# Renaming of the pooling reciprocal-count tile, a trimmed helper signature in the projection phase, and the placement of the semaphore table merge in the combine phase

A Trainium2 kernel in raw Bass, reviewed for correctness before it was run.

## The reference

~~~python
import math
import jax, jax.numpy as jnp
from jax import lax
import numpy as np
D_MODEL = 1024
BATCH = 1
SEQ = 512
DEPTH = 1
F32 = jnp.float32
EPS = 1e-6
NEG_INF = -1e30
N_BRANCH = 4
BRANCH_W = D_MODEL // 2
HEAD_DIM = 64
Q_BLOCK = 128
DA_HEADS = BRANCH_W // (2 * HEAD_DIM)
CONV_W = 3
POOL_WINDOWS = (2, 4, 8, 16)
N_POOL = len(POOL_WINDOWS)
POOL_GROUP = BRANCH_W // N_POOL
SW_WINDOW = 128
SW_Q_HEADS = BRANCH_W // HEAD_DIM
SW_KV_HEADS = 2
SW_REP = SW_Q_HEADS // SW_KV_HEADS
PEER_HEADS = 8
PEER_NKEYS = 128
PEER_EXPERTS = PEER_NKEYS * PEER_NKEYS
PEER_DKEY = 256
PEER_TOPK = 16
PEER_CHUNK = 128
COL_SIZES = (
    DA_HEADS * 2 * HEAD_DIM, DA_HEADS * 2 * HEAD_DIM, DA_HEADS * 2 * HEAD_DIM,
    BRANCH_W, BRANCH_W, BRANCH_W,
    BRANCH_W,
    SW_Q_HEADS * HEAD_DIM, SW_KV_HEADS * HEAD_DIM, SW_KV_HEADS * HEAD_DIM,
    N_BRANCH * D_MODEL,
)
IN_COLS = sum(COL_SIZES)
SPLIT_POINTS = tuple(int(v) for v in np.cumsum(COL_SIZES)[:-1])
kernel_name = 'hybrid_gated_parallel_mixers_peer'
def rmsnorm(x, g):
    xf = x.astype(F32)
    y = xf * lax.rsqrt(jnp.mean(xf * xf, axis=-1, keepdims=True) + EPS)
    return (y * g.astype(F32)).astype(x.dtype)
def diff_attention(q, k, v, lam_q1, lam_k1, lam_q2, lam_k2, g_subln, lam_init):
    Bn, S = q.shape[0], q.shape[1]
    lam = (jnp.exp(jnp.sum(lam_q1.astype(F32) * lam_k1.astype(F32)))
           - jnp.exp(jnp.sum(lam_q2.astype(F32) * lam_k2.astype(F32))) + lam_init)
    scale = HEAD_DIM ** -0.5
    outs = []
    for i in range(S // Q_BLOCK):
        q0 = i * Q_BLOCK
        kend = q0 + Q_BLOCK
        s = jnp.einsum('bqhcd,bkhcd->bhcqk', q[:, q0:kend], k[:, :kend]).astype(F32) * scale
        causal = jnp.arange(kend)[None, :] <= (q0 + jnp.arange(Q_BLOCK))[:, None]
        p = jax.nn.softmax(jnp.where(causal, s, NEG_INF), axis=-1)
        attn = p[:, :, 0] - lam * p[:, :, 1]
        outs.append(jnp.einsum('bhqk,bkhe->bqhe', attn.astype(v.dtype), v[:, :kend]))
    o = jnp.concatenate(outs, axis=1)
    o = rmsnorm(o, g_subln) * (1.0 - lam_init)
    return o.reshape(Bn, S, DA_HEADS * 2 * HEAD_DIM)
def short_conv_mixer(gate_b, gate_c, xt, conv_w):
    S = xt.shape[1]
    z = gate_c * xt
    zp = jnp.pad(z, ((0, 0), (CONV_W - 1, 0), (0, 0)))
    y = sum(conv_w[j] * zp[:, j:j + S] for j in range(CONV_W))
    return gate_b * y
def multiscale_pool(z, w_pool, pool_scale):
    Bn, S, _ = z.shape
    zg = z.astype(F32).reshape(Bn, S, N_POOL, POOL_GROUP)
    cs = jnp.cumsum(zg, axis=1)
    pos1 = jnp.arange(1, S + 1)
    means = []
    for gi, w in enumerate(POOL_WINDOWS):
        cp = jnp.pad(cs[:, :, gi], ((0, 0), (w, 0), (0, 0)))
        win_sum = cp[:, w:] - cp[:, :S]
        count = jnp.minimum(pos1, w).astype(F32)
        means.append(win_sum / count[None, :, None])
    d = jnp.stack(means, axis=2) - zg
    y = jnp.einsum('bsgc,gce->bsge', d, w_pool.astype(F32))
    return (y.reshape(Bn, S, BRANCH_W) * pool_scale.astype(F32)).astype(z.dtype)
def sliding_window_sink_attention(q, k, v, sinks):
    Bn, S = q.shape[0], q.shape[1]
    nb = S // Q_BLOCK
    qb = q.reshape(Bn, nb, Q_BLOCK, SW_KV_HEADS, SW_REP, HEAD_DIM)
    def with_prev(t):
        t = t.reshape(Bn, nb, Q_BLOCK, SW_KV_HEADS, HEAD_DIM)
        prev = jnp.pad(t, ((0, 0), (1, 0), (0, 0), (0, 0), (0, 0)))[:, :nb]
        return jnp.concatenate([prev, t], axis=2)
    kk, vv = with_prev(k), with_prev(v)
    s = jnp.einsum('bnqgrd,bnkgd->bngrqk', qb, kk).astype(F32) * (HEAD_DIM ** -0.5)
    qi = jnp.arange(Q_BLOCK)[:, None]
    kj = jnp.arange(2 * Q_BLOCK)[None, :]
    rel = qi + Q_BLOCK - kj
    band = (rel >= 0) & (rel < SW_WINDOW)
    valid = band[None] & ((jnp.arange(nb)[:, None, None] > 0) | (kj >= Q_BLOCK)[None])
    s = jnp.where(valid[None, :, None, None], s, NEG_INF)
    sink = sinks.astype(F32).reshape(SW_KV_HEADS, SW_REP)[None, None, :, :, None, None]
    sink = jnp.broadcast_to(sink, s.shape[:-1] + (1,))
    p = jax.nn.softmax(jnp.concatenate([s, sink], axis=-1), axis=-1)[..., :-1]
    o = jnp.einsum('bngrqk,bnkgd->bnqgrd', p.astype(v.dtype), vv)
    return o.reshape(Bn, S, SW_Q_HEADS * HEAD_DIM)
def peer_ffn(h, w_q, sub_keys, u_experts, v_experts):
    Bn, S, D = h.shape
    T = Bn * S
    ht = h.reshape(T, D)
    q = (ht @ w_q).reshape(T, PEER_HEADS, 2, PEER_DKEY // 2)
    s = jnp.einsum('thpd,pnd->thpn', q, sub_keys).astype(F32)
    top_s, top_i = lax.top_k(s, PEER_TOPK)
    cand_s = (top_s[:, :, 0, :, None] + top_s[:, :, 1, None, :]).reshape(T, PEER_HEADS, -1)
    cand_i = (top_i[:, :, 0, :, None] * PEER_NKEYS + top_i[:, :, 1, None, :]).reshape(T, PEER_HEADS, -1)
    best_s, best_pos = lax.top_k(cand_s, PEER_TOPK)
    idx = jnp.take_along_axis(cand_i, best_pos, axis=-1)
    g = jax.nn.softmax(best_s, axis=-1)
    nchunk = T // PEER_CHUNK
    def expert_chunk(args):
        xc, ic, gc = args
        act = jax.nn.gelu(jnp.einsum('cd,chkd->chk', xc, u_experts[ic]).astype(F32), approximate=False)
        wgt = (gc * act).astype(xc.dtype)
        return jnp.einsum('chk,chkd->cd', wgt, v_experts[ic])
    out = lax.map(expert_chunk, (ht.reshape(nchunk, PEER_CHUNK, D),
                                 idx.reshape(nchunk, PEER_CHUNK, PEER_HEADS, PEER_TOPK),
                                 g.reshape(nchunk, PEER_CHUNK, PEER_HEADS, PEER_TOPK)))
    return out.reshape(Bn, S, D)
def hybrid_layer(x, mod, g_norm1, w_in, lam_q1, lam_k1, lam_q2, lam_k2, g_subln, conv_w,
                 w_pool, pool_scale, sinks, w_branch, w_o, g_norm2, w_q, sub_keys,
                 u_experts, v_experts, lam_init):
    Bn, S, _ = x.shape
    shift1, scale1, gate1, shift2, scale2, gate2 = [m[:, None, :] for m in jnp.split(mod, 6, axis=-1)]
    h = rmsnorm(x, g_norm1) * (1.0 + scale1) + shift1
    aq, ak, av, bb, bc, bx, cz, dq, dk, dv, gl = jnp.split(h @ w_in, SPLIT_POINTS, axis=-1)
    ya = diff_attention(aq.reshape(Bn, S, DA_HEADS, 2, HEAD_DIM),
                        ak.reshape(Bn, S, DA_HEADS, 2, HEAD_DIM),
                        av.reshape(Bn, S, DA_HEADS, 2 * HEAD_DIM),
                        lam_q1, lam_k1, lam_q2, lam_k2, g_subln, lam_init)
    yb = short_conv_mixer(bb, bc, bx, conv_w)
    yc = multiscale_pool(cz, w_pool, pool_scale)
    yd = sliding_window_sink_attention(dq.reshape(Bn, S, SW_Q_HEADS, HEAD_DIM),
                                       dk.reshape(Bn, S, SW_KV_HEADS, HEAD_DIM),
                                       dv.reshape(Bn, S, SW_KV_HEADS, HEAD_DIM), sinks)
    branches = jnp.einsum('bsgc,gcd->bsgd', jnp.stack([ya, yb, yc, yd], axis=2), w_branch)
    gates = jax.nn.sigmoid(gl.reshape(Bn, S, N_BRANCH, D_MODEL))
    mixed = jnp.sum(gates * branches, axis=2) @ w_o
    x = x + gate1 * mixed
    h2 = rmsnorm(x, g_norm2) * (1.0 + scale2) + shift2
    return x + gate2 * peer_ffn(h2, w_q, sub_keys, u_experts, v_experts)
def setup_inputs(seed: int = 0) -> dict:
    key = jax.random.key(seed)
    ks = jax.random.split(key, 24)
    L, D = DEPTH, D_MODEL
    def nrm(k, shape, scale):
        return jax.random.normal(k, shape, F32) * scale
    return {
        'x': nrm(ks[0], (BATCH, SEQ, D), 1.0),
        'c': nrm(ks[1], (BATCH, D), 1.0),
        'w_ada': nrm(ks[2], (L, D, 6 * D), 0.5 * D ** -0.5),
        'b_ada': nrm(ks[3], (L, 6 * D), 0.01),
        'g_norm1': 1.0 + nrm(ks[4], (L, D), 0.02),
        'w_in': nrm(ks[5], (L, D, IN_COLS), D ** -0.5),
        'lam_q1': nrm(ks[6], (L, HEAD_DIM), 0.1),
        'lam_k1': nrm(ks[7], (L, HEAD_DIM), 0.1),
        'lam_q2': nrm(ks[8], (L, HEAD_DIM), 0.1),
        'lam_k2': nrm(ks[9], (L, HEAD_DIM), 0.1),
        'g_subln': 1.0 + nrm(ks[10], (L, 2 * HEAD_DIM), 0.02),
        'conv_w': nrm(ks[11], (L, CONV_W, BRANCH_W), CONV_W ** -0.5),
        'w_pool': nrm(ks[12], (L, N_POOL, POOL_GROUP, POOL_GROUP), POOL_GROUP ** -0.5),
        'pool_scale': 1.0 + nrm(ks[13], (L, BRANCH_W), 0.1),
        'sinks': nrm(ks[14], (L, SW_Q_HEADS), 1.0),
        'w_branch': nrm(ks[15], (L, N_BRANCH, BRANCH_W, D), BRANCH_W ** -0.5),
        'w_o': nrm(ks[16], (L, D, D), D ** -0.5),
        'g_norm2': 1.0 + nrm(ks[17], (L, D), 0.02),
        'w_q': nrm(ks[18], (L, D, PEER_HEADS * PEER_DKEY), D ** -0.5),
        'sub_keys': nrm(ks[19], (L, 2, PEER_NKEYS, PEER_DKEY // 2), (PEER_DKEY // 2) ** -0.5),
        'u_experts': nrm(ks[20], (L, PEER_EXPERTS, D), D ** -0.5),
        'v_experts': nrm(ks[21], (L, PEER_EXPERTS, D), 1.0),
        'g_final': 1.0 + nrm(ks[22], (D,), 0.02),
    }
def reference(x, c, w_ada, b_ada, g_norm1, w_in, lam_q1, lam_k1, lam_q2, lam_k2, g_subln,
              conv_w, w_pool, pool_scale, sinks, w_branch, w_o, g_norm2, w_q, sub_keys,
              u_experts, v_experts, g_final):
    c_act = jax.nn.silu(c)
    for l in range(DEPTH):
        mod = c_act @ w_ada[l] + b_ada[l]
        lam_init = 0.8 - 0.6 * math.exp(-0.3 * l)
        x = hybrid_layer(x, mod, g_norm1[l], w_in[l], lam_q1[l], lam_k1[l], lam_q2[l], lam_k2[l],
                         g_subln[l], conv_w[l], w_pool[l], pool_scale[l], sinks[l], w_branch[l],
                         w_o[l], g_norm2[l], w_q[l], sub_keys[l], u_experts[l], v_experts[l],
                         lam_init)
    return rmsnorm(x, g_final)
_drawn_inputs = setup_inputs
def setup_inputs(seed=0):
    import zlib
    import numpy as np
    out = dict(_drawn_inputs(seed))
    spreads = {}
    factors = {'g_norm1': 3.394,
     'lam_q1': 64.0,
     'lam_k1': 18.167,
     'lam_q2': 3.318,
     'lam_k2': 200.0,
     'g_subln': 45.376,
     'sinks': 57.88,
     'g_final': 22.689,
     'pool_scale': 7.864,
     'g_norm2': 8.0,
     'w_q': 2.998,
     'sub_keys': 2.97,
     'u_experts': 3.328,
     'v_experts': 2.986}
    for name, (base, spread) in spreads.items():
        noise = np.random.default_rng([zlib.crc32(name.encode()), seed]).standard_normal(out[name].shape)
        drawn = base * np.exp(spread * noise) if base else spread * noise
        out[name] = __import__('jax').numpy.asarray(drawn.astype(out[name].dtype))
    for name, factor in factors.items():
        out[name] = (out[name] * factor).astype(out[name].dtype)
    return out
~~~

## The kernel before

This version passed the check below.

Parts that the change does not touch are left out, as marked.

~~~python
from contextlib import ExitStack
import concourse.bass as bass
from concourse import mybir
P = 128
F32 = mybir.dt.float32
F32R = mybir.dt.float32r
BF16 = mybir.dt.bfloat16
U32 = mybir.dt.uint32
ALU = mybir.AluOpType
ACT = mybir.ActivationFunctionType
AX = mybir.AxisListType
EPS = 1e-6
NEG = -1e30
FLT_MAX = 3.4028234663852886e38
DOWN = 2.0 ** -60
UP = 2.0 ** -30
O_BOUND = 2.0 ** 66
SQ_DOWN = 2.0 ** -16
LAM_INIT = 0.2
D = 1024
S = 512
TT = S // P
KD = D // P
BW = 256
HALF = D // 2
CB = HALF // P
NBR = 4
HD = 64
HA = 4
IN_COLS = 8448
MIX_BLOCKS = 17
GATE_BLOCKS = 16
ADA_BLOCKS = 6 * D // BW
PH = 8
NK = 128
TOPK = 16
NE = NK * NK
V_C, V_ADA, V_G1, V_G2, V_CONV, V_POOL, V_SUB = 0, 8, 56, 64, 72, 84, 88
V_ROWS = 89
M_AQ, M_AK, M_AV, M_BB, M_BC, M_BX, M_CZ, M_DQ, M_DK, M_DV = 0, 4, 8, 12, 16, 20, 24, 28, 32, 33
# ... lines 41 to 48 left out
KB = 1024
KEEP_AT = 16512
LOW = KEEP_AT + 2 * KB
H_AT, Y_AT, XT_AT, X2_AT, MERGED_AT = LOW, LOW + 32 * KB, LOW + 96 * KB, LOW + 112 * KB, LOW + 128 * KB
class Kit:
# ... lines 54 to 62 left out
    def ps(self, name, shape, dt=F32):
        return self.stack.enter_context(self.nc.psum_tensor(f"{self.tag}_{name}", shape, dt))
    def sem(self, name):
        return self.stack.enter_context(self.nc.semaphore(f"{self.tag}_{name}"))
    def count(self, name):
        return Count(self.sem(name))
def rows_mm(nc, banks, ones, diag, ready):
    for j in range(2):
        ins = nc.tensor.matmul(banks[j][:, :], ones[:, :], diag[:, 4 * j:4 * j + 4, :].rearrange("p k n -> p (k n)"), start=True, stop=True)
# ... lines 72 to 85 left out
def rstd_dve_out(nc, dve, sig, root, fin, ready=None):
    chained(dve, sig, nc.vector.reciprocal(root, root))
    last = nc.vector.scalar_tensor_tensor(root, root, UP, fin, ALU.mult, ALU.mult)
    if ready is None:
# ... lines 90 to 106 left out
def phase_condition(nc, a, keep, raw, w_in, space, w_hi_ok, w_lo_ok):
    with ExitStack() as stack:
# ... lines 109 to 119 left out
        hf = k.sb("hf", [P, KD, S])
        p_cols = k.ps("cols", [P, 512])
        p_mod = k.ps("mod", [P, 512])
        p_x = [k.ps(f"x{j}", [P, KD, P]) for j in range(2)]
        rows_in, lam_in, x_in = k.sem("rows_in"), k.sem("lam_in"), k.sem("x_in")
        ada_in = [k.sem(f"ada_in{j}") for j in range(4)]
        ada_last, blk_ok = k.sem("ada_last"), k.sem("blk_ok")
        const, cols_t, cols_ok, sil_ok, mod_mm = (k.sem(n) for n in ("const", "cols_t", "cols_ok", "sil_ok", "mod_mm"))
        lam_e, ssq_ok, root_ok, xn_ok, x_t, h_ok, hi_ok = (
            k.sem(n) for n in ("lam_e", "ssq_ok", "root_ok", "xn_ok", "x_t", "h_ok", "hi_ok"))
        coef_ok, lam_s, hv_ok, fac_ok = (k.sem(n) for n in ("coef_ok", "lam_s", "hv_ok", "fac_ok"))
        dve_c, pool_c, acc_c = k.count("dve_chain"), k.count("pool_chain"), k.count("acc_chain")
        ada = a["w_ada"][0].rearrange("(k p) n -> p k n", p=P)
        coef = (keep["scale1"], keep["mod"])
        w = a["w_in"][0].rearrange("(k p) n -> p k n", p=P)
        assert k.at <= XT_AT + 68 * KB
# ... lines 136 to 151 left out
        def _(sp):
            sp.dma_start(x[:, :, :], a["x"][0].rearrange("(i p) d -> p i d", p=P)).then_inc(x_in, 16)
            sp.wait_ge(const, 5)
            for dst, src in vectors:
                sp.dma_start(dst, src).then_inc(rows_in, 16)
            for j in range(4):
                for half in range(2):
                    ks = slice(4 * half, 4 * half + 4)
                    sp.dma_start(ring[j][:, ks, :], ada[:, ks, j * S:(j + 1) * S]).then_inc(ada_last if j == 3 and half else ada_in[j], 16)
            for n, name in enumerate(("lam_q1", "lam_k1", "lam_q2", "lam_k2")):
                sp.dma_start(lamv[:, n, :], a[name].to_broadcast([P, HD])).then_inc(lam_in, 16)
            sp.dma_start(keep["sinks"][:, :], a["sinks"].to_broadcast([P, 8])).then_inc(lam_in, 16)
            for b in range(4):
                sp.dma_start(raw[b][:, :, :], w[:, :, b * BW:(b + 1) * BW]).then_inc(w_in[b], 16)
            sp.wait_ge(lam_in, 80)
        @block.gpsimd
        def _(pool):
            nc.gpsimd.memset(rows[:, :], 0.0).then_inc(const, 1)
            nc.gpsimd.memset(keep["eps"][:, :], EPS * DOWN).then_inc(const, 1)
            nc.gpsimd.memset(keep["ones"][:, :], 1.0).then_inc(const, 1)
            nc.gpsimd.memset(keep["invn"][:, :], 0.0).then_inc(const, 1)
            chained(pool, pool_c, nc.gpsimd.memset(keep["ident"][:, :], 0.0))
            nc.gpsimd.affine_select(out=keep["ident"][:, :], in_=keep["ident"][:, :], compare_op=ALU.not_equal, fill=1.0,
                                    base=0, pattern=[[-1, P]], channel_multiplier=1).then_inc(const, 1)
        @block.scalar
        def _(act):
            act.wait_ge(ssq_ok, 2)
            act.wait_ge(const, 5)
            nc.scalar.activation(root[:, :], root[:, :], ACT.Sqrt, bias=keep["eps"][:, :], scale=DOWN / D).then_inc(root_ok, 1)
            act.wait_ge(cols_ok, 1)
            nc.scalar.activation(keep["csil"][:, :], keep["cols"][:, V_C:V_C + KD], ACT.Silu).then_inc(sil_ok, 1)
            act.wait_ge(fac_ok, 1)
            for i in range(TT):
                nc.scalar.activation(xn[:, i, :], x[:, i, :], ACT.Copy, scale=root[:, i:i + 1]).then_inc(xn_ok, 1)
            act.wait_ge(lam_s, 2)
            nc.scalar.activation(lams[:, 2:4], lams[:, 0:2], ACT.Exp).then_inc(lam_e, 1)
            act.wait_ge(w_in[0], 16)
            act.wait_ge(acc_c.sem, KD)
            nc.scalar.activation(w_parts[:, 0], raw[0][:, :, :], ACT.Copy).then_inc(w_hi_ok, 1)
# ... lines 191 to 199 left out
        def _(dve):
# ... lines 201 to 206 left out
            dve.wait_ge(cols_t, 1)
            nc.vector.tensor_copy(keep["cols"][:, :], p_cols[:, 0:V_ROWS]).then_inc(cols_ok, 1)
            dve.wait_ge(root_ok, 1)
            rstd_dve_out(nc, dve, dve_c, root[:, :], fin[:, :], fac_ok)
# ... lines 211 to 224 left out
            dve.wait_ge(mod_mm, 1)
            nc.vector.tensor_tensor(keep["mod"][:, 0:2 * KD], p_mod[:, 0:2 * KD], keep["cols"][:, V_ADA:V_ADA + 2 * KD], ALU.add).then_inc(coef_ok, 1)
            dve.wait_ge(coef_ok, 1)
            nc.vector.scalar_tensor_tensor(keep["scale1"][:, :], keep["mod"][:, KD:2 * KD], 1.0, keep["cols"][:, V_G1:V_G1 + KD], ALU.add, ALU.mult).then_inc(coef_ok, 1)
            dve.wait_ge(coef_ok, 2)
            def low(i):
# ... lines 231 to 247 left out
        def _(pe):
            pe.wait_ge(rows_in, len(vectors) * 16)
            pe.wait_ge(const, 5)
            nc.tensor.transpose(p_cols[:, 0:P], rows[:, :], keep["ident"][:, :]).then_inc(cols_t, 1)
            def transposes(i):
                pe.wait_ge(xn_ok, i + 1)
                for c in range(KD):
                    ins = nc.tensor.transpose(p_x[i % 2][:, c, :], xn[:, i, c * P:(c + 1) * P], keep["ident"][:, :])
                ins.then_inc(x_t, 1)
            transposes(0)
            transposes(1)
            for b in range(4):
# ... lines 260 to 267 left out
                for c in range(4 * b, 4 * b + 4):
                    ins = nc.tensor.matmul(p_mod[:, c:c + 1], acc[:, c // KD, c % KD * P:(c % KD + 1) * P], keep["ones"][:, 0:1], start=True, stop=True)
            ins.then_inc(mod_mm, 1)
            for i in range(2, TT):
# ... lines 272 to 274 left out
def phase_project(nc, a, keep, xt, space, raw, w_in, hi_ok, lo_ok):
    with ExitStack() as stack:
# ... lines 277 to 282 left out
        ring = [ka.sb(f"ada{j}", [P, KD, S]) for j in range(2)]
        p_mod = k.ps("mod", [P, 4 * KD])
        ada_in = [k.sem(f"ada_in{j}") for j in range(2)]
        share_ok, order_ok, mod_mm, mod_ok = (k.sem(n) for n in ("share_ok", "order_ok", "mod_mm", "mod_ok"))
# ... lines 287 to 289 left out
        NB = MIX_BLOCKS
        block = stack.enter_context(nc.Block())
        def cols(b):
            return w[:, :, bass.ds(b * BW, BW)]
        @block.sync
        def _(sp):
            for j in range(2):
                sp.dma_start(ring[j][:, :, :], ada[:, :, 2 * D + j * S:2 * D + (j + 1) * S]).then_inc(ada_in[j], 16)
            def load(b, j):
                sp.wait_ge(lo_ok, b - 3)
                sp.dma_start(raw[j][:, :, :], cols(b)).then_inc(w_in[j], 16)
            with sp.Fori(1, NB // 4) as i:
                for j in range(4):
# ... lines 303 to 312 left out
        @block.scalar
        def _(act):
            def store(b, j):
                for m in range(2):
                    act.wait_ge(mm, 2 * b + m + 1)
                    nc.scalar.activation(xt[:, bass.ds(2 * b + m, 1), :], acc[2 * (j % 2) + m][:, :], ACT.Copy).then_inc(out_ok, 1)
            split_hi(act, 1, 1, 0, True)
            store(0, 0)
            for b in range(1, 4):
                split_hi(act, b + 1, (b + 1) % 4, (b + 1) // 4)
                store(b, b)
            with act.Fori(1, NB // 4) as i:
                for j in range(4):
                    split_hi(act, 4 * i + j + 1, (j + 1) % 4, i + (j + 1) // 4)
                    store(4 * i + j, j)
            store(NB - 1, 0)
        @block.vector
        def _(dve):
            def split_lo(b, j, first=False):
                dve.wait_ge(hi_ok, b + 1)
                nc.vector.tensor_tensor(lo[j % 2][:, :, :], raw[j][:, :, :], hi[j % 2][:, :, :].bitcast(F32),
                                        ALU.subtract).then_inc(lo_ok, 1)
            def shares(i, steps):
                for n in steps:
                    x, c = n // KD, n % KD
                    o = share[:, x * S:(x + 1) * S]
                    if c == 0:
                        dve.wait_ge(ada_in[x], 16 * i + 16)
                        nc.vector.tensor_scalar(o, ring[x][:, 0, :], keep["csil"][:, 0:1], None, ALU.mult).then_inc(share_ok, 1)
                    else:
                        dve.wait_ge(share_ok, 16 * i + n)
                        nc.vector.scalar_tensor_tensor(o, ring[x][:, c, :], keep["csil"][:, c:c + 1], o, ALU.mult, ALU.add).then_inc(share_ok, 1)
            def turn(i, first=False):
                if not first:
                    split_lo(4 * i, 0)
                split_lo(4 * i + 1, 1)
                if not first:
                    dve.wait_ge(order_ok, i)
                shares(i, range(0, 5))
                split_lo(4 * i + 2, 2)
                shares(i, range(5, 11))
                split_lo(4 * i + 3, 3)
                shares(i, range(11, 16))
                dve.wait_ge(share_ok, 16 * i + 16)
# ... lines 357 to 360 left out
            with dve.Fori(1, NB // 4) as i:
                turn(i)
            split_lo(NB - 1, 0)
            dve.wait_ge(mod_mm, 4)
            nc.vector.tensor_tensor(keep["mod"][:, 2 * KD:], p_mod[:, :], keep["cols"][:, V_ADA + 2 * KD:V_ADA + 6 * KD], ALU.add).then_inc(mod_ok, 1)
            dve.wait_ge(mod_ok, 1)
            nc.vector.scalar_tensor_tensor(keep["scale2"][:, :], keep["mod"][:, 4 * KD:5 * KD], 1.0, keep["cols"][:, V_G2:V_G2 + KD],
                                           ALU.add, ALU.mult).then_inc(mod_ok, 1)
        @block.tensor
        def _(pe):
# ... lines 371 to 380 left out
            def section(i):
                pe.wait_ge(order_ok, i + 1)
                for m in range(KD):
                    ins = nc.tensor.matmul(p_mod[:, bass.ds(KD * i + m, 1)], ordered[:, m * P:(m + 1) * P], keep["ones"][:, 0:1], start=True, stop=True)
                ins.then_inc(mod_mm, 1)
            for b in range(4):
# ... lines 387 to 394 left out
def phase_mix(nc, a, keep, xt, y_hi, y_lo, tanhs):
    units = [u for i in range(TT) for u in [("A", i, h) for h in range(HA)] + [("B", i, g) for g in range(2)]]
    NU = len(units)
    with ExitStack() as stack:
# ... lines 399 to 406 left out
        pad = [k.sb(f"pad{j}", [P, 16 + S]) for j in range(2)]
        rcount = k.sb("rcount", [P, 16])
        wpool = k.sb("wpool", [P, 4, P])
        small = {n: k.sb(n, [P, 2, 4]) for n in ("mx", "nm", "z", "r", "sd", "es")}
# ... lines 411 to 424 left out
        NG = NBR * KD
        names = ("g_in0 g_in1 g_hi g_lo g_mm th_ok th_out0 th_out1 masks small_in vt vn_ok sc stats exped normed tr pt_ok pv o_ok pool_d pw y2_ok conv_ok "
                 "ssq_ok root_ok on_ok yt y0_ok pads subg_ok").split()
        sem = {n: k.sem(n) for n in names}
        dve_c, pool_c = k.count("dve_chain"), k.count("pool_chain")
        block = stack.enter_context(nc.Block())
        scale = HD ** -0.5
# ... lines 432 to 459 left out
            for j in range(2):
                sp.wait_ge(sem[f"th_out{j}"], 16 * NG // 2)
            sp.wait_ge(sem["small_in"], 80)
        @block.gpsimd
        def _(pool):
            nc.gpsimd.memset(causal[:, :], 0.0).then_inc(sem["pads"], 1)
            nc.gpsimd.memset(band[:, :], 0.0).then_inc(sem["pads"], 1)
            nc.gpsimd.memset(pad[0][:, 0:16], 0.0).then_inc(sem["pads"], 1)
            nc.gpsimd.memset(pad[1][:, 0:16], 0.0).then_inc(sem["pads"], 1)
            pool.wait_ge(sem["pads"], 4)
            nc.gpsimd.affine_select(out=causal[:, :], in_=causal[:, :], compare_op=ALU.is_ge, fill=NEG, base=S - P,
                                    pattern=[[-1, S]], channel_multiplier=1).then_inc(sem["masks"], 1)
            chained(pool, pool_c, nc.gpsimd.affine_select(out=band[:, :], in_=band[:, :], compare_op=ALU.is_gt, fill=NEG, base=0,
                                                         pattern=[[1, 2 * P]], channel_multiplier=-1))
            nc.gpsimd.affine_select(out=band[:, :], in_=band[:, :], compare_op=ALU.is_ge, fill=NEG, base=P,
                                    pattern=[[-1, 2 * P]], channel_multiplier=1).then_inc(sem["masks"], 1)
            chained(pool, pool_c, nc.gpsimd.iota(rcount[:, :], pattern=[[1, 16]], base=1, channel_multiplier=0,
                                                 allow_small_or_imprecise_dtypes=True))
            nc.gpsimd.tensor_copy(keep["invn"][:, :], rcount[:, :]).then_inc(sem["pads"], 1)
            pool.wait_ge(sem["y2_ok"], 1)
            for g in range(4):
                w = 2 << g
                src, at = xt[:, M_CZ + g, :], 0
                chained(pool, pool_c, nc.gpsimd.tensor_copy(pad[0][:, 16:], src))
                for level in range(g + 1):
                    sh = 1 << level
                    chained(pool, pool_c, nc.gpsimd.tensor_tensor(pad[1 - at][:, 16:], pad[at][:, 16:], pad[at][:, 16 - sh:16 + S - sh], ALU.add))
                    at = 1 - at
                t = pad[at]
                nc.gpsimd.tensor_scalar(t[:, 16 + w:], t[:, 16 + w:], 1.0 / w, None, ALU.mult).then_inc(pool_c.sem, 1)
                nc.gpsimd.tensor_tensor(t[:, 16:16 + w], t[:, 16:16 + w], keep["invn"][:, 0:w], ALU.mult).then_inc(pool_c.sem, 1)
                pool_c.n += 2
                pool.wait_ge(pool_c.sem, pool_c.n)
                nc.gpsimd.tensor_tensor(src, t[:, 16:], src, ALU.subtract).then_inc(sem["pool_d"], 1)
                pool.wait_ge(sem["pool_d"], g + 1)
            z = xt[:, M_BX:M_BX + 4, :]
            chained(pool, pool_c, nc.gpsimd.tensor_tensor(z, z, xt[:, M_BC:M_BC + 4, :], ALU.mult))
            for c in range(CB):
                y, zc = xt[:, M_BC + c, :], xt[:, M_BX + c, :]
                taps = [keep["cols"][:, V_CONV + 4 * j + c:V_CONV + 4 * j + c + 1] for j in range(3)]
                chained(pool, pool_c, nc.gpsimd.tensor_scalar(y, zc, taps[2], None, ALU.mult))
                for back, tap in ((1, taps[1]), (2, taps[0])):
                    n = S - back
                    tmp = pad[back - 1][:, 16:16 + n]
                    chained(pool, pool_c, nc.gpsimd.tensor_scalar(tmp, zc[:, 0:n], tap, None, ALU.mult))
                    chained(pool, pool_c, nc.gpsimd.tensor_tensor(y[:, back:], y[:, back:], tmp, ALU.add))
                chained(pool, pool_c, nc.gpsimd.tensor_tensor(y, y, xt[:, M_BB + c, :], ALU.mult))
                chained(pool, pool_c, nc.gpsimd.tensor_copy(y_hi[:, 1, c, :], y))
                nc.gpsimd.tensor_tensor(y_lo[:, 1, c, :], y, y_hi[:, 1, c, :].bitcast(F32), ALU.subtract).then_inc(sem["conv_ok"], 1)
            pool.wait_ge(sem["conv_ok"], 4)
# ... lines 510 to 512 left out
        def _(act):
# ... lines 514 to 556 left out
            for g in range(4):
                split_hi(NU + 1 + g)
                tanh(NU + g)
                act.wait_ge(sem["pw"], g + 1)
                nc.scalar.activation(xt[:, M_CZ + g, :], p_w[:, :], ACT.Copy, scale=keep["cols"][:, V_POOL + g:V_POOL + g + 1]).then_inc(sem["y2_ok"], 1)
            split_hi(NU + 5)
            tanh(NU + 4)
            act.wait_ge(sem["ssq_ok"], 2)
            nc.scalar.activation(root[:, :], root[:, :], ACT.Sqrt, bias=keep["eps"][:, :], scale=DOWN / SQ_DOWN / P).then_inc(sem["root_ok"], 1)
            act.wait_ge(sem["subg_ok"], 1)
            def head_out(h):
                act.wait_ge(sem["yt"], h + 1)
                nc.scalar.activation(xt[:, M_AQ + h, :], p_s[h % 2][:, 0:S], ACT.Copy, scale=subg[:, :]).then_inc(sem["y0_ok"], 1)
            split_hi(NU + 6)
            tanh(NU + 5)
            head_out(0)
            split_hi(NU + 7)
            head_out(1)
            tanh(NU + 6)
            head_out(2)
            tanh(NU + 7)
            head_out(3)
        @block.vector
        def _(dve):
            nc.vector.tensor_scalar(subg[:, :], keep["cols"][:, V_SUB:V_SUB + 1], 1.0 - LAM_INIT, None, ALU.mult).then_inc(sem["subg_ok"], 1)
            dve.wait_ge(sem["pads"], 5)
            nc.vector.reciprocal(keep["invn"][:, :], keep["invn"][:, :]).then_inc(sem["y2_ok"], 1)
            dve.wait_ge(sem["masks"], 2)
            def scores_in(n):
                (kind, i, h), b = units[n], n % 2
                m, w = group(n), width(units[n])
                t = view(sm[:, b, :], n)
                mask = causal[:, S - w:] if kind == "A" else band[:, 2 * P - w:]
                dve.wait_ge(sem["sc"], n + 1)
                if n >= 2:
                    dve.wait_ge(sem["tr"], n - 1)
                dve_c.inc(nc.vector.scalar_tensor_tensor(t, view(p_s[b][:, :], n), scale, mask.rearrange("p (o w) -> p o w", o=1).broadcast_to([P, m, w]),
                                                         ALU.mult, ALU.add))
                dve.wait_ge(dve_c.sem, dve_c.n)
                mx, nm = small["mx"][:, b, 0:m], small["nm"][:, b, 0:m]
                chained(dve, dve_c, nc.vector.reduce_max(mx, t, AX.X))
                if kind == "B":
                    sink = keep["sinks"][:, 4 * h:4 * h + 4].rearrange("p (pair odd) -> p odd pair", odd=2)
                    mx2, sd2 = (small[x][:, b, :].rearrange("p (odd pair) -> p odd pair", odd=2) for x in ("mx", "sd"))
                    chained(dve, dve_c, nc.vector.tensor_tensor(mx2, mx2, sink, ALU.max))
                    chained(dve, dve_c, nc.vector.tensor_tensor(sd2, sink, mx2, ALU.subtract))
                nc.vector.tensor_scalar(nm, mx, -1.0, None, ALU.mult).then_inc(sem["stats"], 1)
            def normalise(n):
# ... lines 605 to 608 left out
                if kind == "A":
                    chained(dve, dve_c, nc.vector.reciprocal(r[:, 0:2], z[:, 0:2]))
                    chained(dve, dve_c, nc.vector.tensor_tensor(r[:, 1:2], r[:, 1:2], keep["neglam"][:, :], ALU.mult))
                    chained(dve, dve_c, nc.vector.tensor_scalar(t[:, 0, :], t[:, 0, :], r[:, 0:1], None, ALU.mult))
                    nc.vector.scalar_tensor_tensor(t[:, 0, :], t[:, 1, :], r[:, 1:2], t[:, 0, :], ALU.mult, ALU.add).then_inc(sem["normed"], 1)
                else:
                    chained(dve, dve_c, nc.vector.tensor_tensor(z, z, small["es"][:, b, :], ALU.add))
                    chained(dve, dve_c, nc.vector.reciprocal(r, z))
                    nc.vector.tensor_tensor(t, t, r.rearrange("p (m o) -> p m o", o=1).broadcast_to([P, 4, width(units[n])]),
                                            ALU.mult).then_inc(sem["normed"], 1)
            def split_lo(n):
                dve.wait_ge(sem["g_hi"], n + 1)
                nc.vector.tensor_tensor(lo[n % 2][:, :, :], raw[n % 2][:, :, :], hi[n % 2][:, :, :].bitcast(F32), ALU.subtract).then_inc(sem["g_lo"], 1)
            scores_in(0)
            split_lo(0)
            for n in range(NU):
                if n + 1 < NU:
                    scores_in(n + 1)
                normalise(n)
                split_lo(n + 1)
            dve.wait_ge(sem["o_ok"], NU)
            dve.wait_ge(sem["tr"], NU)
            o = xt[:, M_AV:M_AV + 4, :].rearrange("p i (h e) -> p (i h) e", e=P)
            sq = sm[:, :, :].rearrange("p b (x e) -> p (b x) e", e=P)
            chained(dve, dve_c, nc.vector.tensor_scalar(sq, o, O_BOUND, -O_BOUND, ALU.min, ALU.max))
            split_lo(NU + 1)
            chained(dve, dve_c, nc.vector.scalar_tensor_tensor(sq, sq, SQ_DOWN, sq, ALU.mult, ALU.mult))
            chained(dve, dve_c, nc.vector.reduce_sum(ssq[:, :], sq, AX.X))
            split_lo(NU + 2)
            rstd_dve_in(nc, sem["ssq_ok"], ssq[:, :], fin[:, :], root[:, :], FLT_MAX * SQ_DOWN)
            for n in range(NU + 3, NU + 6):
                split_lo(n)
            dve.wait_ge(sem["root_ok"], 1)
            rstd_dve_out(nc, dve, dve_c, root[:, :], fin[:, :])
            nc.vector.tensor_tensor(o, o, root[:, :].rearrange("p (x o) -> p x o", o=1).broadcast_to([P, 16, P]),
                                    ALU.mult).then_inc(sem["on_ok"], 1)
            split_lo(NU + 6)
            split_lo(NU + 7)
        @block.tensor
        def _(pe):
            ident = keep["ident"][:, :]
            for half in range(2):
                for j in range(8):
                    i, h = 2 * half + j // 4, j % 4
                    ins = nc.tensor.transpose(p_s[half][:, j * P:(j + 1) * P], xt[:, M_AV + h, i * P:(i + 1) * P], ident)
                ins.then_inc(sem["vt"], 1)
            for i in range(TT):
                ins = nc.tensor.transpose(p_t[:, i, :], xt[:, M_DV, i * P:(i + 1) * P], ident)
            ins.then_inc(sem["vt"], 1)
            pe.wait_ge(sem["small_in"], 80)
# ... lines 659 to 710 left out
            for g in range(4):
                gate_product(NU + g)
                pe.wait_ge(sem["pool_d"], g + 1)
                if g:
                    pe.wait_ge(sem["y2_ok"], g + 1)
                else:
                    pe.wait_ge(sem["th_ok"], NU)
# ... lines 718 to 728 left out
def phase_gate(nc, a, keep, xt, y_hi, y_lo, tanhs, m_hi, m_lo, gate1, gate2_row, w_o, wo_in, x2, x_in):
    with ExitStack() as stack:
# ... lines 731 to 772 left out
        def _(act):
# ... lines 774 to 781 left out
            def diagonals(at):
                for c in range(KD):
                    nc.scalar.activation(diag[:, c, :], keep["ident"][:, :], ACT.Copy, scale=keep["mod"][:, at + c:at + c + 1]).then_inc(sem["diag_ok"], 1)
            split(0, 0, False)
            split(0, 1, False)
# ... lines 787 to 884 left out
def phase_out(nc, keep, m_hi, m_lo, gate1, raw, w_in, x2, x_in, ahead):
    with ExitStack() as stack:
# ... lines 887 to 901 left out
        NB = D // BW
# ... lines 903 to 909 left out
        def _(act):
# ... lines 911 to 913 left out
            for i in range(TT):
                r = root[:, i:i + 1]
                act.wait_ge(sem["ssq_ok"], 2 * i + 2)
                nc.scalar.activation(r, r, ACT.Sqrt, bias=keep["eps"][:, :], scale=DOWN / D).then_inc(sem["root_ok"], 1)
                act.wait_ge(sem["x_t"], i + 1)
                ts = slice(i * P, (i + 1) * P)
# ... lines 920 to 1107 left out
PLAIN = 64
PICK = 56
SOFT_AT = 60
CH = 32
CHUNKS = S // CH
GTOK = 8
GT = 4
AT0_AT, V_AT = Y_AT + 24 * KB, X2_AT + 76 * KB
UNROLL = 8
def phase_experts(nc, a, keep, scores, acts, gates, raw, u_in, v, at0, v_in, w_in0):
    with ExitStack() as stack:
# ... lines 1119 to 1160 left out
        TILES = NE // P
        TURNS = (TILES - PLAIN) // UNROLL
        STEPS = 1 + 5 * 2 * PH + 2 + 5 * PH + 2 + 2 + 2 * 3 + 17
        @block.sync
        def _(sp):
# ... lines 1166 to 1178 left out
            def turn(i, last=False):
                for x in range(UNROLL // 2):
# ... lines 1181 to 1183 left out
                    if last and x == UNROLL // 2 - 2:
                        vv, av = expert_groups(a, acts)
                        sp.dma_start(v[:, :, :], vv[0]).then_inc(v_in, 16)
                        sp.dma_start(at0[:, :, :], av[0]).then_inc(w_in0, 16)
                    if x % 2:
                        gates_out(2 * i + x // 2, x // 2)
# ... lines 1190 to 1197 left out
        def _(pool):
            nc.gpsimd.iota(iota16[:, :], pattern=[[1, TOPK]], base=0, channel_multiplier=0,
                           allow_small_or_imprecise_dtypes=True).then_inc(sem["iota_ok"], 1)
            nc.gpsimd.iota(iota[:, :, :], pattern=[[1, P], [0, 2 * GTOK]], base=0, channel_multiplier=0,
                           allow_small_or_imprecise_dtypes=True).then_inc(sem["iota_ok"], 1)
            def split_lo(t, j, wait=True):
                pool.wait_ge(sem["hi_ok"], t + 1)
                if wait:
# ... lines 1206 to 1256 left out
        def _(dve):
# ... lines 1258 to 1355 left out
            def turn(i, first=False, last=False):
                for x in range(UNROLL):
# ... lines 1358 to 1364 left out
                    dve.wait_ge(sem["hot_ok"], 2 * g + 1)
                    ones = m[:, :, 0:GTOK].rearrange("p i (o t) -> p i o t", o=1).broadcast_to([P, P, 3, GTOK])
                    w = parts[:, bass.ds(g, 1), :, :].broadcast_to([P, P, 3, GTOK])
                    nc.vector.tensor_tensor(h[:, :, :, :], ones, w, ALU.mult).then_inc(sem["hot_ok"], 1)
                    if not (last and x >= UNROLL - 2):
                        transposes(t + 2, (x + 2) % 4)
# ... lines 1371 to 1375 left out
        def _(pe):
            ident = keep["ident"][:, :]
            def product(t, j, wait=True):
                pe.wait_ge(sem["lo_ok"], t + 1)
# ... lines 1380 to 1394 left out
            for s in range(3):
                for i in range(TT):
                    ins = nc.tensor.transpose(p_g[s][:, i, :], sel[:, s, i, :], ident)
                ins.then_inc(sem["slot_t"], 1)
            product(PLAIN - 2, 2)
# ... lines 1400 to 1418 left out
def phase_combine(nc, a, keep, acts, gates, gate2_row, x2, out, v, at0, v_in, w_in0):
    with ExitStack() as stack:
# ... lines 1421 to 1425 left out
        k.at = AT0_AT + 8 * KB
        v_lo.append(k.sb("v_lo1", [P, GT, D], F32R))
        gt = [k.sb(f"gt{j}", [P, CHUNKS, GT * CH]) for j in range(2)]
        acc = k.sb("acc", [P, TT, D])
        assert k.at <= X2_AT
        k.at = X2_AT + 16 * KB
        w_hi = [k.sb(f"w_hi{j}", [P, GT, S], F32R) for j in range(2)]
        w_lo = [k.sb(f"w_lo{j}", [P, GT, S], F32R) for j in range(2)]
        gate2 = k.sb("gate2", [P, D])
        g_fin = k.sb("g_fin", [P, D])
        ssq, fin, root = (k.sb(n, [P, TT]) for n in ("ssq", "fin", "root"))
        sq = k.sb("sq", [P, D])
        assert k.at <= V_AT
        p_o = [k.ps(f"o{j}", [P, S]) for j in range(8)]
        names = ("w_in1 w0_ok hi0_ok gf_in vhi_ok vlo_ok w_ok whi_ok wlo_ok mm add_ok "
                 "ssq_ok root_ok y_ok out_ok").split()
        sem = {n: k.sem(n) for n in names}
        dve_c = k.count("dve_chain")
        block = stack.enter_context(nc.Block())
        sem |= {"v_in": v_in, "w_in0": w_in0}
        vv, av = expert_groups(a, acts)
        gv = gates.rearrange("c j (g x) t -> g j c (x t)", x=GT)
        NG = NE // P // GT
        @block.sync
        def _(sp):
            def load(g, j):
                sp.wait_ge(sem["vlo_ok"], g)
                sp.dma_start(v[:, :, :], vv[g]).then_inc(sem["v_in"], 16)
                sp.wait_ge(sem["wlo_ok"], g - 1)
                sp.dma_start(at[j][:, :, :], av[g]).then_inc(sem[f"w_in{j}"], 16)
                sp.dma_start(gt[j][:, :, :], gv[g]).then_inc(sem[f"w_in{j}"], 16)
            sp.dma_start(gt[0][:, :, :], gv[0]).then_inc(sem["w_in0"], 16)
            sp.wait_ge(sem["vlo_ok"], 1)
            sp.dma_start(v[:, :, :], vv[1]).then_inc(sem["v_in"], 16)
            sp.dma_start(at[1][:, :, :], av[1]).then_inc(sem["w_in1"], 16)
            sp.dma_start(gt[1][:, :, :], gv[1]).then_inc(sem["w_in1"], 16)
            sp.dma_start(g_fin[:, :], a["g_final"].rearrange("(o d) -> o d", o=1).to_broadcast([P, D])).then_inc(sem["gf_in"], 16)
            sp.dma_start(gate2[:, :], gate2_row.to_broadcast([P, D])).then_inc(sem["gf_in"], 16)
# ... lines 1464 to 1482 left out
        def _(act):
            act.wait_ge(sem["v_in"], 16)
            for x in range(GT):
                nc.scalar.activation(v_hi[0][:, x, :], v[:, x, :], ACT.Copy).then_inc(sem["hi0_ok"] if x < GT - 1 else sem["vhi_ok"], 1)
            def split(g, j, first=False):
                act.wait_ge(sem["v_in"], 16 * g + 16)
                if not first:
                    act.wait_ge(sem["mm"], 8 * g - 8)
# ... lines 1491 to 1500 left out
            for i in range(TT):
                act.wait_ge(sem["ssq_ok"], 2 * i + 2)
                r = root[:, i:i + 1]
                nc.scalar.activation(r, r, ACT.Sqrt, bias=keep["eps"][:, :], scale=DOWN / D).then_inc(sem["root_ok"], 1)
        @block.vector
        def _(dve):
# ... lines 1507 to 1526 left out
            ins.then_inc(sem["vlo_ok"], 1)
            dve.wait_ge(sem["w_in0"], 32)
            for x in range(GT + 1):
                if x < GT:
# ... lines 1531 to 1571 left out
                pe.wait_ge(sem["vlo_ok"], g + 1)
                pe.wait_ge(sem["wlo_ok"], g + 1)
                for n in range(8):
                    if not first:
                        pe.wait_ge(sem["add_ok"], 8 * g + n - 7)
                    ts, cs = slice(n // 2 * P, (n // 2 + 1) * P), slice(n % 2 * S, (n % 2 + 1) * S)
                    for x in range(GT):
                        ins = three(nc, p_o[n][:, :], (w_hi[j][:, x, ts], w_lo[j][:, x, ts]), (v_hi[j][:, x, cs], v_lo[j][:, x, cs]), x == 0, x == GT - 1)
                    ins.then_inc(sem["mm"], 1)
            group(0, 0, True)
            group(1, 1)
            with pe.Fori(1, NG // 2) as i:
                for j in range(2):
                    group(2 * i + j, j)
def program(nc, a, out, stop=99):
    with ExitStack() as top:
        k = Kit(nc, top, "keep", KEEP_AT)
        keep = {n: k.sb(n, shape) for n, shape in (
            ("ident", [P, P]), ("ones", [P, P]), ("invn", [P, 16]), ("eps", [P, 1]), ("cols", [P, V_ROWS]), ("mod", [P, 48]),
            ("scale1", [P, KD]), ("scale2", [P, KD]), ("csil", [P, KD]), ("neglam", [P, 1]), ("sinks", [P, 8]))}
        assert k.at <= LOW
        kh = Kit(nc, top, "h", H_AT)
        keep["h_hi"], keep["h_lo"] = (kh.sb(n, [P, KD, S], F32R) for n in ("hi", "lo"))
        kw = Kit(nc, top, "w_in", XT_AT + 68 * KB)
        w_raw, w_in = [kw.sb(f"raw{j}", [P, KD, BW]) for j in range(4)], [kw.sem(f"in{j}") for j in range(4)]
        w_hi_ok, w_lo_ok = kw.sem("hi_ok"), kw.sem("lo_ok")
        ky = Kit(nc, top, "y", Y_AT)
        y_hi, y_lo = (ky.sb(n, [P, NBR * CB, S], F32R) for n in ("hi", "lo"))
        phase_condition(nc, a, keep, w_raw, w_in, y_hi, w_hi_ok, w_lo_ok)
        if stop <= 1:
            return
        xt = Kit(nc, top, "mixin", XT_AT).sb("xt", [P, 2 * MIX_BLOCKS, S])
        phase_project(nc, a, keep, xt, y_hi, w_raw, w_in, w_hi_ok, w_lo_ok)
        if stop <= 2:
            return
        tanhs = nc.dram_tensor("gate_tanhs", [NBR * KD, P, S], F32, kind="Internal").ap()
        phase_mix(nc, a, keep, xt, *(y[:, :, :].rearrange("p (g c) t -> p g c t", c=CB) for y in (y_hi, y_lo)), tanhs)
# ... lines 1609 to 1616 left out
        gate2_row = nc.dram_tensor("gate2_row", [1, D], F32, kind="Internal").ap()
# ... lines 1618 to 1638 left out
        acts = nc.dram_tensor("expert_acts", [NE // P, P, S], F32, kind="Internal").ap()
        gates = nc.dram_tensor("expert_gates", [CHUNKS, P, P, CH], F32, kind="Internal").ap()
        v0 = Kit(nc, top, "v", V_AT)
        v_ahead = (v0.sb("raw", [P, GT, D]), Kit(nc, top, "at0", AT0_AT).sb("raw", [P, GT, S]), v0.sem("in"), v0.sem("w_in0"))
        phase_experts(nc, a, keep, scores, acts, gates, u_raw, u_in, *v_ahead)
        if stop <= 7:
            return
        phase_combine(nc, a, keep, acts, gates, gate2_row, x2, out, *v_ahead)
_INS = ["x", "c", "w_ada", "b_ada", "g_norm1", "w_in", "lam_q1", "lam_k1", "lam_q2", "lam_k2", "g_subln", "conv_w", "w_pool",
        "pool_scale", "sinks", "w_branch", "w_o", "g_norm2", "w_q", "sub_keys", "u_experts", "v_experts", "g_final"]
def kernel(**inputs):
# ... lines 1650 to 1655 left out
    for name in _INS:
        arr = _np.ascontiguousarray(inputs[name])
        arrays[f"in_{name}_dram"] = arr
        args[name] = nc.dram_tensor(f"in_{name}_dram", arr.shape, _mybir.dt.from_np(arr.dtype), kind="ExternalInput").ap()
    out = nc.dram_tensor("out_0_dram", (1, S, D), F32, kind="ExternalOutput").ap()
# ... lines 1661 to 1664 left out
~~~

## The change

This is a tidying pass over a working kernel. The persistent 16-column tile that holds the reciprocals of the pooling window counts takes the descriptive name `inv_count`. The projection phase's `split_lo` drops a parameter that its body never reads. In the combine phase, the two semaphores handed over from the expert phase join the local table before the block is opened, so that the whole table is complete at that point. The instruction stream is meant to stay the same.

~~~diff
--- before.py
+++ after.py
@@ -168,9 +168,9 @@
         def _(pool):
             nc.gpsimd.memset(rows[:, :], 0.0).then_inc(const, 1)
             nc.gpsimd.memset(keep["eps"][:, :], EPS * DOWN).then_inc(const, 1)
             nc.gpsimd.memset(keep["ones"][:, :], 1.0).then_inc(const, 1)
-            nc.gpsimd.memset(keep["invn"][:, :], 0.0).then_inc(const, 1)
+            nc.gpsimd.memset(keep["inv_count"][:, :], 0.0).then_inc(const, 1)
             chained(pool, pool_c, nc.gpsimd.memset(keep["ident"][:, :], 0.0))
             nc.gpsimd.affine_select(out=keep["ident"][:, :], in_=keep["ident"][:, :], compare_op=ALU.not_equal, fill=1.0,
                                     base=0, pattern=[[-1, P]], channel_multiplier=1).then_inc(const, 1)
         @block.scalar
@@ -327,9 +327,9 @@
                     store(4 * i + j, j)
             store(NB - 1, 0)
         @block.vector
         def _(dve):
-            def split_lo(b, j, first=False):
+            def split_lo(b, j):
                 dve.wait_ge(hi_ok, b + 1)
                 nc.vector.tensor_tensor(lo[j % 2][:, :, :], raw[j][:, :, :], hi[j % 2][:, :, :].bitcast(F32),
                                         ALU.subtract).then_inc(lo_ok, 1)
             def shares(i, steps):
@@ -474,9 +474,9 @@
             nc.gpsimd.affine_select(out=band[:, :], in_=band[:, :], compare_op=ALU.is_ge, fill=NEG, base=P,
                                     pattern=[[-1, 2 * P]], channel_multiplier=1).then_inc(sem["masks"], 1)
             chained(pool, pool_c, nc.gpsimd.iota(rcount[:, :], pattern=[[1, 16]], base=1, channel_multiplier=0,
                                                  allow_small_or_imprecise_dtypes=True))
-            nc.gpsimd.tensor_copy(keep["invn"][:, :], rcount[:, :]).then_inc(sem["pads"], 1)
+            nc.gpsimd.tensor_copy(keep["inv_count"][:, :], rcount[:, :]).then_inc(sem["pads"], 1)
             pool.wait_ge(sem["y2_ok"], 1)
             for g in range(4):
                 w = 2 << g
                 src, at = xt[:, M_CZ + g, :], 0
@@ -486,9 +486,9 @@
                     chained(pool, pool_c, nc.gpsimd.tensor_tensor(pad[1 - at][:, 16:], pad[at][:, 16:], pad[at][:, 16 - sh:16 + S - sh], ALU.add))
                     at = 1 - at
                 t = pad[at]
                 nc.gpsimd.tensor_scalar(t[:, 16 + w:], t[:, 16 + w:], 1.0 / w, None, ALU.mult).then_inc(pool_c.sem, 1)
-                nc.gpsimd.tensor_tensor(t[:, 16:16 + w], t[:, 16:16 + w], keep["invn"][:, 0:w], ALU.mult).then_inc(pool_c.sem, 1)
+                nc.gpsimd.tensor_tensor(t[:, 16:16 + w], t[:, 16:16 + w], keep["inv_count"][:, 0:w], ALU.mult).then_inc(pool_c.sem, 1)
                 pool_c.n += 2
                 pool.wait_ge(pool_c.sem, pool_c.n)
                 nc.gpsimd.tensor_tensor(src, t[:, 16:], src, ALU.subtract).then_inc(sem["pool_d"], 1)
                 pool.wait_ge(sem["pool_d"], g + 1)
@@ -579,9 +579,9 @@
         @block.vector
         def _(dve):
             nc.vector.tensor_scalar(subg[:, :], keep["cols"][:, V_SUB:V_SUB + 1], 1.0 - LAM_INIT, None, ALU.mult).then_inc(sem["subg_ok"], 1)
             dve.wait_ge(sem["pads"], 5)
-            nc.vector.reciprocal(keep["invn"][:, :], keep["invn"][:, :]).then_inc(sem["y2_ok"], 1)
+            nc.vector.reciprocal(keep["inv_count"][:, :], keep["inv_count"][:, :]).then_inc(sem["y2_ok"], 1)
             dve.wait_ge(sem["masks"], 2)
             def scores_in(n):
                 (kind, i, h), b = units[n], n % 2
                 m, w = group(n), width(units[n])
@@ -1440,10 +1440,10 @@
         names = ("w_in1 w0_ok hi0_ok gf_in vhi_ok vlo_ok w_ok whi_ok wlo_ok mm add_ok "
                  "ssq_ok root_ok y_ok out_ok").split()
         sem = {n: k.sem(n) for n in names}
         dve_c = k.count("dve_chain")
+        sem |= {"v_in": v_in, "w_in0": w_in0}
         block = stack.enter_context(nc.Block())
-        sem |= {"v_in": v_in, "w_in0": w_in0}
         vv, av = expert_groups(a, acts)
         gv = gates.rearrange("c j (g x) t -> g j c (x t)", x=GT)
         NG = NE // P // GT
         @block.sync
@@ -1586,9 +1586,9 @@
 def program(nc, a, out, stop=99):
     with ExitStack() as top:
         k = Kit(nc, top, "keep", KEEP_AT)
         keep = {n: k.sb(n, shape) for n, shape in (
-            ("ident", [P, P]), ("ones", [P, P]), ("invn", [P, 16]), ("eps", [P, 1]), ("cols", [P, V_ROWS]), ("mod", [P, 48]),
+            ("ident", [P, P]), ("ones", [P, P]), ("inv_count", [P, 16]), ("eps", [P, 1]), ("cols", [P, V_ROWS]), ("mod", [P, 48]),
             ("scale1", [P, KD]), ("scale2", [P, KD]), ("csil", [P, KD]), ("neglam", [P, 1]), ("sinks", [P, 8]))}
         assert k.at <= LOW
         kh = Kit(nc, top, "h", H_AT)
         keep["h_hi"], keep["h_lo"] = (kh.sb(n, [P, KD, S], F32R) for n in ("hi", "lo"))
~~~

## The check

The check is the build for the chip, then a run in the instruction-level simulator with its race detector on. The run must end, and the outputs must be finite and agree with the reference within bounds. The ways it can end:

A. it passes
B. a data race: two accesses to the same memory (SBUF, PSUM or DRAM) that nothing orders, a PSUM bank conflict among them
C. a semaphore race: a wait that different increments can meet, or an increment or clear that is not ordered with a wait and can change what the wait sees
D. deadlock or hang: instructions wait on each other for ever, whether the build finds the cycle, the simulator stops, or the run times out
E. NaN or inf turns up in an output or on the way
F. wrong values: finite, but they differ from the reference by more than the check allows
G. a read of memory that was never written or still holds another tile's data, or an access out of bounds
H. the build refuses the kernel: no space, an operand or instruction that the hardware rules do not allow, or a check of the builder such as low-precision accumulation
I. the chip stops the program with an error

## The review, before the run

The diff has three independent edits. For each, the question is whether any emitted instruction, address or semaphore changes, and whether any Python name is left dangling.

**1. `invn` becomes `inv_count`.**
- The key is created in `program` by `keep = {n: k.sb(n, shape) ...}`. It keeps third position and shape `[P, 16]`, so every later offset in the `keep` area is unchanged.
- Per-partition bytes, assuming dense packing: 512 + 512 + 64 + 4 + 356 + 192 + 32 + 32 + 32 + 4 + 32 = 1772. This is under the 2048 that `LOW = KEEP_AT + 2 * KB` allows, so `assert k.at <= LOW` holds as before.
- All shown users are renamed: the memset in `phase_condition`, the Pool `tensor_copy`, the Pool `tensor_tensor` with `[:, 0:w]`, and the DVE `reciprocal` (both operands). The largest `w` is 16, which fits the tile.
- A leftover `keep["invn"]` in an omitted part would raise KeyError at build. The tile's life is closed by the shown lines: zero, copy from `rcount`, reciprocal, multiply. No other phase needs it.

Ordering around that tile:
- `const` receives rows, eps, ones, `inv_count` and the affine_select, which makes 5. The waits are `wait_ge(const, 5)`.
- `pads` receives four memsets and the `tensor_copy`, which makes 5. DVE waits `sem["pads"], 5` before the reciprocal.
- The iota of `rcount` is chained before the copy that reads it.
- The reciprocal gives `y2_ok` its first increment. Pool waits `sem["y2_ok"], 1` before the multiplies.
- The four ACT evacuations raise `y2_ok` to 5. PE waits `g + 1` for g of 1 to 3, so the counts agree.
- The two Pool products on disjoint column ranges of `t` each increment `pool_c.sem`. `pool_c.n += 2` and the wait after it cover both before the subtract.

**2. `def split_lo(b, j)` in `phase_project`.**
- The body never read `first`, so its instructions are the same. Only a caller passing a third argument could break it.
- The shown calls, `split_lo(4 * i, 0)`, `(4 * i + 1, 1)`, `(4 * i + 2, 2)`, `(4 * i + 3, 3)` and `(NB - 1, 0)`, all pass two.
- `turn` keeps its own `first` and uses it locally.
- Lines 357 to 360 are hidden. They should hold the reorder that feeds `order_ok` and the first call of `turn`.
- A separate call for block 0 is not needed there. The high part of block 0 is made in `phase_condition` (`w_parts[:, 0] ... w_hi_ok`), and ACT in `phase_project` begins with `split_hi(act, 1, 1, 0, True)`.
- The counts fit that reading. The first turn handles blocks 1 to 3, the loop handles 4 to 15, and the tail handles 16. With block 0's increment, `lo_ok` reaches 17, and `wait_ge(lo_ok, b - 3)` for b = 4 is met by block 0.
- The `split_hi` and `split_lo` of other phases are separate local functions. The `True` in `split_hi` does not reach this one.

**3. `sem |= {"v_in": v_in, "w_in0": w_in0}` before `nc.Block()`.**
- `sem` already exists on that line, and both values are function arguments. The update allocates no semaphore and emits no instruction.
- Every lookup of `sem["v_in"]` and `sem["w_in0"]` comes later, inside the engine bodies.
- No key in `names` collides: it has `w_in1` but neither `v_in` nor `w_in0`.
- The handover counts stand: `w_in0` gets 16 from the expert phase's `at0` load and 16 from `gt[0]`, and DVE waits 32. `v_in` starts at 16 and is waited at `16 * g + 16`.

No PSUM tile, dtype, access pattern, arithmetic or DMA changes, so races, hangs, numerics and out-of-bounds reads stay as in the version that passed.

The place that deserves the least trust is the hidden group at lines 357 to 360, where a stale third argument to `split_lo` would stop the build. The block-0 accounting argues against one.

Chances: A 96%, B 0.5%, C 0.5%, D 0.5%, E 0.2%, F 0.5%, G 0.3%, H 1.3%, I 0.2%.

Forecast: A

## The result

The version passed the check.

## Why

The version passed, so the build for the chip, the simulator run, the race detector and the comparison with the reference were all satisfied. The edits hold because none of them alters an instruction, an address or a semaphore count, as far as the printed code goes.

**The renamed tile.** `("inv_count", [P, 16])` stands in the same place in the tuple with the same shape, so tiles allocated after it keep their places. With four-byte elements, packed densely, the area would need 1772 of 2048 bytes per partition, and `assert k.at <= LOW` still holds. The phases find the tile by a string key. One use left as `keep["invn"]` would raise a KeyError while the kernel is built. Pointing the Pool multiply at another existing key, such as `ones`, would build and could give finite wrong means over the first `w` positions. Both slips are not run.

**The order around that tile.** Pool writes it with `nc.gpsimd.tensor_copy(keep["inv_count"][:, :], rcount[:, :]).then_inc(sem["pads"], 1)`. That is the fifth increment of `pads` after four memsets, and DVE waits for it with `dve.wait_ge(sem["pads"], 5)`. The in-place reciprocal raises `y2_ok` to 1, and Pool passes `pool.wait_ge(sem["y2_ok"], 1)` before its multiplies.

`y2_ok` is also raised by ACT, which could in principle meet that wait early. The printed lines point against it. ACT evacuates only after `act.wait_ge(sem["pw"], g + 1)`. PE waits on `pool_d` before it goes on to the pool product, and Pool raises `pool_d` only past its wait on `y2_ok`. The pool product and the line that raises `pw` are not printed, so that link is an inference, consistent with a clean race detector. Lowering the `pads` wait to 4 would let DVE read the tile before the copy landed; not run.

**The shorter signature.** `def split_lo(b, j):` drops a parameter that the printed body does not read. The printed calls in that phase pass two arguments. The diff does not touch lines 357 to 360, so a third argument there would still be present and would raise a TypeError at build. The pass excludes that for every call the build makes. `first` remains a parameter of `turn`, where it does decide whether block `4 * i` is split and whether `order_ok` is awaited. Removing it there would change the counts; not run.

**The merged table.** `sem |= {"v_in": v_in, "w_in0": w_in0}` still follows `sem = {n: k.sem(n) for n in names}` and still precedes every engine body. It allocates nothing, since both values are arguments. Placed above the `sem = {...}` line it would fail, because `sem` would not yet exist; not run. The wait `dve.wait_ge(sem["w_in0"], 32)` still counts 16 from the `at0` load in the expert phase and 16 from `gt[0]`.

**What is not settled.** One pass does not prove that the two instruction streams are identical; that rests on reading. Nothing shows a run with any of the three edits applied alone, nor any timing.

## On a chip

By the code, the edits give a chip nothing new to meet, since no instruction, address or semaphore count changes in the printed code; no chip run is shown. A simulator pass leaves the accuracy of the `Sqrt`, `Silu` and `Exp` activations open, because the Trainium skill's page "ScalarE: Activation LUTs" describes them as table fits that are not exact in fp32, and nothing shown says whether the simulator reproduces those tables.

## The review in hindsight

The forecast was right. The deciding step was to sort the diff into three edits and ask of each "whether any emitted instruction, address or semaphore changes, and whether any Python name is left dangling". That reduced the risk to a build-time name or argument error.

The review then placed the least trust at lines 357 to 360. It used the counts of `lo_ok` (1 for block 0, then 1 to 3, 4 to 15 and 16, making 17) to argue that no special call for block 0 stood there. That argument rests on block 0's low part being made in `phase_condition`, whose raise of `w_lo_ok` is not printed; that the phase is handed `w_lo_ok` supports it. The pass shows that no call the build made carried a third argument, not whether a call for block 0 with two arguments stood there.

One real gap is small. For `y2_ok` the review checked that increments and waits agree in number, but did not say why the ACT increments cannot meet Pool's wait for 1 before the reciprocal does. The chain from `y2_ok` through `pool_d` to `pw` is what rules that out, if `pw` is raised by the pool product. Since the change left those waits alone and the earlier version had passed, the gap did not bear on the forecast.

## What to carry to other kernels

For a rename or a trimmed signature, check that every lookup and every call follows, and that allocation order and shape stay the same. A key or argument left behind fails at build if the build reaches that line, while a name that resolves to the wrong existing tile can build and give wrong numbers. When a table update moves, check that it follows the table's creation and precedes the first lookup, and that it allocates nothing. When one semaphore is raised by two engines, as `y2_ok` is here, ask which increment meets each wait as well as whether the totals agree.
